# A change to a kernel

A Trainium2 kernel in Tile. Each change is traced through the code before it is run; then its result is given, and at the end why.

## The inputs

From the reference program:

~~~python
D_MODEL = 2048
BATCH = 1
SEQ = 512
DEPTH = 2
HEAD_DIM = 128
N_HEADS_A = D_MODEL // HEAD_DIM
N_KV_A = 4
ROT_DIM = HEAD_DIM // 4
IDX_HEADS = 16
IDX_DIM = 64
IDX_ROT = IDX_DIM // 4
TOPK_MAX = 256
N_HEADS_B = D_MODEL // HEAD_DIM
N_KV_B = 4
BLOCK_Q = 128
PLE_DIM = 256
ROPE_THETA = 500000.0
LN_EPS = 1e-5
N_A_LAYERS = DEPTH // 2
N_B_LAYERS = DEPTH - N_A_LAYERS
ALPHA = (2.0 * DEPTH) ** 0.25
BETA = (8.0 * DEPTH) ** -0.25
WIDTH_A = N_HEADS_A * HEAD_DIM
KVW_A = N_KV_A * HEAD_DIM
SPLITS_A = tuple(int(c) for c in np.cumsum([WIDTH_A, KVW_A, KVW_A, WIDTH_A, IDX_HEADS * IDX_DIM, IDX_DIM]))
COLS_A = WIDTH_A + 2 * KVW_A + WIDTH_A + IDX_HEADS * IDX_DIM + IDX_DIM + IDX_HEADS
WIDTH_B = N_HEADS_B * HEAD_DIM
KVW_B = N_KV_B * HEAD_DIM
kernel_name = "yoco_dsa_stickbreaking_deepnorm_ple"
_drawn_inputs = setup_inputs
def setup_inputs(seed: int = 0) -> dict:
    key = jax.random.key(seed)
    ks = jax.random.split(key, 12)
    nrm = jax.random.normal
    x = nrm(ks[0], (BATCH, SEQ, D_MODEL), jnp.float32)
    p = nrm(ks[1], (DEPTH, BATCH, SEQ, PLE_DIM), jnp.float32)
    positions = jnp.broadcast_to(jnp.arange(SEQ, dtype=jnp.int32)[None, :], (BATCH, SEQ))
    w_in_a = nrm(ks[2], (N_A_LAYERS, D_MODEL, COLS_A), jnp.float32) * D_MODEL ** -0.5
    w_o_a = nrm(ks[3], (N_A_LAYERS, WIDTH_A, D_MODEL), jnp.float32) * (WIDTH_A ** -0.5 * BETA)
    w_kv_b = nrm(ks[4], (D_MODEL, 2 * KVW_B), jnp.float32) * D_MODEL ** -0.5
    w_in_b = nrm(ks[5], (N_B_LAYERS, D_MODEL, 2 * WIDTH_B), jnp.float32) * D_MODEL ** -0.5
    w_o_b = nrm(ks[6], (N_B_LAYERS, WIDTH_B, D_MODEL), jnp.float32) * (WIDTH_B ** -0.5 * BETA)
    ln_g = 1.0 + 0.02 * nrm(ks[7], (DEPTH, D_MODEL), jnp.float32)
    ln_b = 0.02 * nrm(ks[8], (DEPTH, D_MODEL), jnp.float32)
    w_ple = nrm(ks[9], (DEPTH, PLE_DIM, D_MODEL), jnp.float32) * PLE_DIM ** -0.5
    w_ple_gate = nrm(ks[10], (DEPTH, D_MODEL, D_MODEL), jnp.float32) * D_MODEL ** -0.5
    return {"x": x, "p": p, "positions": positions, "w_in_a": w_in_a, "w_o_a": w_o_a,
            "w_kv_b": w_kv_b, "w_in_b": w_in_b, "w_o_b": w_o_b, "ln_g": ln_g, "ln_b": ln_b,
            "w_ple": w_ple, "w_ple_gate": w_ple_gate}
def setup_inputs(seed=0):
    import zlib
    import numpy as np
    out = dict(_drawn_inputs(seed))
    spreads = {}
    factors = {}
    for name, (base, spread) in spreads.items():
        noise = np.random.default_rng([zlib.crc32(name.encode()), seed]).standard_normal(out[name].shape)
        drawn = base * np.exp(spread * noise) if base else spread * noise
        out[name] = __import__('jax').numpy.asarray(drawn.astype(out[name].dtype))
    for name, factor in factors.items():
        out[name] = (out[name] * factor).astype(out[name].dtype)
    return out
~~~

## The kernel

This version passes the check below. Parts that the changes do not touch are left out, as marked.

~~~python
import math
from collections import deque
from contextlib import ExitStack
import concourse.bass as bass
import concourse.tile as tile
from concourse import mybir
from concourse._compat import with_exitstack
from concourse.masks import make_identity
F32 = mybir.dt.float32
F32R = mybir.dt.float32r
I32 = mybir.dt.int32
AF = mybir.ActivationFunctionType
# ... lines 13 to 15 left out
T = 512
H = T // 2
D = 2048
NK = D // 128
NSEL = 128
ALPHA = 4.0 ** 0.25
# ... lines 22 to 31 left out
TWO_PI_PARTS = []
# ... lines 33 to 37 left out
def run(gen):
    for _ in gen:
        pass
def steps(gen, n):
    for _ in range(n):
        next(gen, None)
# ... lines 44 to 75 left out
):
    nc = tc.nc
    pe = nc.tensor
    pinned = [False]
# ... lines 80 to 101 left out
    top = ctx.enter_context(tc.tile_pool(name="top", bufs=1))
    ctx.enter_context(tc.tile_pool(name="edge", bufs=1, side="right")).tile([128, 24], F32, name="edge")
    dram = ctx.enter_context(tc.tile_pool(name="dram", bufs=1, space=DRAM))
    psum = ctx.enter_context(tc.tile_pool(name="psum", bufs=1, space=PSUM))
    ctx.enter_context(tc.manual_schedule(engines={nc.tensor.engine}))
    def bank(i, name="ps"):
        return psum.tile([128, 512], F32, name=name, tag=f"bank{i}")
    def split(hi, lo, src, eng=dve):
        act.activation(hi, src, AF.Copy)
        eng.tensor_tensor(lo, src, hi.bitcast(F32), ALU.subtract)
# ... lines 112 to 122 left out
    F = [top.tile([128, 4, T], F32, name=f"f{c}") for c in range(4)]
    def fblock(n):
        return F[n // 4][:, n % 4]
# ... lines 126 to 131 left out
    def plain(kb):
        return XH[kb], XL[kb]
    units = []
    def add_job(src, c0, n=512, nk=NK, strassen=False):
        if n <= 128:
            units.extend((src.rearrange("(k p) n -> p k n", p=128)[:, k : k + 8, c0 : c0 + n],) for k in (0, 8))
            return
        step = nk // 2
        for k in range(step):
            a, b = (k, k + step) if strassen else (2 * k, 2 * k + 1)
            units.append((src, a, b, c0, n))
# ... lines 143 to 148 left out
    def next_raw():
        while sent[0] < len(units) and len(raws) < (6 if homes and sent[0] in kv_units else 3):
# ... lines 151 to 154 left out
                raw = top.tile([128, 2, 512], F32, name="raw", tag="raw", bufs=3)
# ... lines 156 to 163 left out
            else:
                src, a, b, c0, n = unit
                rows = src.rearrange("(k p) n -> p k n", p=128)
# ... lines 167 to 183 left out
    class Ahead:
        def __init__(self, items, n):
            self.items, self.n, self.waiting, self.rest = items, n, deque(), 0
        def prime(self):
            while len(self.waiting) < self.n:
                it = next(self.items, None)
                if it is None:
                    break
                self.waiting.append(it)
            return self
        def __next__(self):
            self.prime()
            if self.rest:
                self.rest -= 1
                return self.waiting.popleft()
            it = next(self.items, None)
            if it is not None:
                self.waiting.append(it)
            return self.waiting.popleft()
    class Fed:
# ... lines 204 to 206 left out
        def push(self):
            it = next(self.items, None)
            if it is not None:
                self.count += 1
                self.waiting.append(it)
        def __next__(self):
            return self.waiting.popleft()
    def weight_parts():
        return tuple(top.tile([128, 512], F32R, name=n, tag=n, bufs=3) for n in ("wh", "wl"))
    def plain_items(jobs):
        for n, nk in jobs:
            if n <= 128:
                for k in range(0, nk, 4):
                    if k % 8 == 0:
                        raw = next_raw()
                    parts = weight_parts()
                    four = [w[:, : 4 * n].rearrange("p (k n) -> p k n", k=4) for w in parts]
# ... lines 224 to 232 left out
    def first_items():
        for k2 in range(NK // 2):
# ... lines 235 to 246 left out
            for c in range(2):
# ... lines 248 to 250 left out
                for a in range(2):
                    wh, wl = weight_parts()
                    if k2 == c == 0:
                        cuts = ((NSEL, T), (0, H), (H, T)) if a == 0 else ((0, T),) * 2
                        for n, (lo, hi) in enumerate(cuts):
                            parts, src = (plain(a), x) if n == 0 else ((wh, wl), raw)
                            hp, lp = (part[:, lo:hi] for part in parts)
# ... lines 258 to 261 left out
                            dve.tensor_tensor(lp, src[:, a, lo:hi], hp.bitcast(F32), ALU.subtract)
                    else:
                        split(wh, wl, raw[:, a])
                    yield wh, wl
    def plain_stream(*jobs):
        return Ahead(plain_items(jobs), 2)
    def gemm_w(items, get, banks, n=512, order=range(NK)):
        for i, kb in enumerate(order):
            wh, wl = next(items)
            x = get(kb)
            for j, out in enumerate(banks):
                a, b = j * 128, min(n, (j + 1) * 128)
                mm3(out[: b - a], (wh[:, a:b], wl[:, a:b]), x, i == 0, i == len(order) - 1)
                yield
    PAIRED = [(c, k) for k in range(4) for c in (0, 1)] + [(c, k) for c in (0, 1) for k in range(4, 8)]
    def gemm_two(items, get, two):
        for c, k2 in PAIRED:
            for kb in (2 * k2, 2 * k2 + 1):
                wh, wl = next(items)
                for j, out in enumerate(two[c]):
                    a, b = j * 128, (j + 1) * 128
                    mm3(out, (wh[:, a:b], wl[:, a:b]), get(kb), kb == 0, kb == NK - 1)
                    yield
    def gemm_close(items, out):
        for kb in range(NK):
            wh, wl = (w[:, :128] for w in next(items))
            x = plain(kb)
            if kb < NK - 1:
                mm3(out, (wh, wl), x, kb == 0, kb == NK - 2)
                yield
                continue
            for t in (slice(0, H), slice(H, T)):
                xh, xl = (part[:, t] for part in x)
# ... lines 295 to 298 left out
    def gemm_x(items, get, banks):
        for kb in range(NK):
            w = next(items)
            xh, xl = get(kb)
            for t, out in enumerate(banks):
                s = slice(t * 128, (t + 1) * 128)
                mm3(out, (xh[:, s], xl[:, s]), w, kb == 0, kb == NK - 1)
                yield
    bg = deque()
    def paced(fn, *args):
        was, pinned[0] = pinned[0], True
        fn(*args)
        pinned[0] = was
    def strictly(fn, *args):
        was, pinned[0] = pinned[0], 2
        fn(*args)
        pinned[0] = was
    def one():
        paced(bg.popleft())
    def pumped_at(gen, when):
        for i, _ in enumerate(gen):
            if bg and i in when:
                one()
            yield
    def pumped(gen, every=1):
        for i, _ in enumerate(gen):
            if bg and i % every == 0:
                one()
            yield
# ... lines 328 to 342 stand in the diff
        ready = prepare(units[0])
        for u, n in enumerate(units, 1):
            q, two, st = ready or prepare(units[u - 1])
            s1, s2, s3, s4 = (st[:, :, i] for i in range(4))
            dve.tensor_tensor(s2, s1, two[1], ALU.subtract)
            dve.tensor_tensor(s4, two[3], s2, ALU.subtract)
            rows = n // 256
            for j in range(rows):
                wh = top.tile([128, 512], F32R, name="wh", tag="wh", bufs=3)
                wl = top.tile([128, 512], F32R, name="wl", tag="wl", bufs=3)
                sh = wp.tile([128, 4, 128], F32R, name="sh", tag="sh", bufs=3)
                sl = wp.tile([128, 4, 128], F32R, name="sl", tag="sl", bufs=3)
                qh, ql = (w.rearrange("p (b c) -> p b c", b=4)[:, 0:3] for w in (wh, wl))
                split(qh, ql, q[:, 1:4, j * 128 : (j + 1) * 128])
                split(sh, sl, st[:, j])
# ... lines 358 to 365 stand in the diff
        def temp():
            made[0] += 1
            return temps[made[0] % len(temps)]
        def parts(src):
            made[1] += 1
            if made[1] in (3, 5):
                pair = room[0].pop()
            elif made[1] < 5 or made[1] % 2 == 0:
                pair = weight_parts()
            else:
                pair = [
                    room[1].tile([128, 4, 128], F32R, name=n, tag=n, bufs=3).rearrange("p a n -> p (a n)")
                    for n in ("sh", "sl")
                ]
            split(*pair, src)
            return pair
        for k in range(8):
            raw = next_raw()
            for a in range(2):
                yield parts(raw[:, a])
        for _ in range(2):
            st = room[1].tile([128, 4 * H], F32, name="st", tag="st", bufs=2)
            temps.extend(st[:, n * T : (n + 1) * T] for n in range(2))
        for k in range(8):
            raw = next_raw()
            s3 = temp()
            dve.tensor_tensor(s3, raw[:, 0], raw[:, 1], ALU.subtract)
            yield parts(raw[:, 0])
            yield parts(s3)
        def sums():
            r0 = next_raw()
            r1 = next_raw()
            s1, s2, s4 = temp(), temp(), temp()
            dve.tensor_tensor(s1, r0[:, 1], r1[:, 1], ALU.add)
            dve.tensor_tensor(s2, s1, r0[:, 0], ALU.subtract)
            dve.tensor_tensor(s4, r1[:, 0], s2, ALU.subtract)
            return s2, s1, s4
        temps.extend(F[1][:, n] for n in (2, 3))
        ready = sums()
        for k in range(8):
            three = ready
            for n, src in enumerate(three):
                if n == 2 and k < 7:
                    ready = sums()
                yield parts(src)
    def gemm_quarters(items, products):
        for k in range(NK // 2):
            for get, outs in products:
                pinned[0] = True
                w = next(items)
                pinned[0] = False
                h, l = get(k)
                for j, out in enumerate(outs):
                    s = slice(j * 128, (j + 1) * 128)
                    mm3(out, (h[:, s], l[:, s]), w, k == 0, k == NK // 2 - 1)
                    yield
    def product_banks(first):
        return [bank((first + i) % 8, f"m{i}").rearrange("p (j t) -> p j t", j=2) for i in range(7)]
    def gemm_s(items, C3, M):
# ... lines 425 to 430 stand in the diff
                pinned[0] = True
                a11, a22, a12, s1, s2, s3, s4 = next(items)
                pinned[0] = False
                terms = ((a11, b11), (a12, b21), (s2, t2), (s3, t3), (s1, t1), (s4, b22), (a22, t4))
                for i, (a, b) in enumerate(terms):
                    first, final = (j == 0, j == 1) if rows == 2 else (i % 2 == 0, i % 2 == 1 or i == 6)
                    mm3(M[i][:, j], a, b, k == 0 and first, k == NK // 2 - 1 and final)
                    yield
    def quarter(x, i, j0=0, rows=2):
        j = j0 + rows * (i % 2 == 0)
        t = H * (i in (1, 2))
        return x[:, j : j + rows, t : t + H]
    def combine(wp, M, dst):
        m1, m2, m6, m7, m5, m3, m4 = M
        u = wp.tile([128, 2, H], F32, name="u", tag="u", bufs=1)[:, : m1.shape[1]]
        c11, c22, c12, c21 = (dst(i) for i in range(4))
        pinned[0] = True
        act.activation(u, m1, AF.Copy)
        act.activation(c21, m7, AF.Copy)
        act.activation(c22, m5, AF.Copy)
        dve.tensor_tensor(c11, m2, u, ALU.add)
        dve.tensor_tensor(u, m6, u, ALU.add)
        pinned[0] = False
        def onto(c):
            dve.tensor_tensor(c, c, u, ALU.add)
        paced(dve.tensor_tensor, c12, m3, c22, ALU.add)
        return [
            lambda: dve.tensor_tensor(c22, c22, c21, ALU.add),
# ... lines 459 to 464 stand in the diff
        c11, c22, c12, c21 = (dst(i) for i in range(4))
        pinned[0] = True
        act.activation(u, m1, AF.Copy)
        for out, a, b, op in (
            (c11, m2, u, ALU.add),
            (u, m6, u, ALU.add),
            (c21, m7, u, ALU.add),
            (c22, m5, c21, ALU.add),
            (c12, m5, u, ALU.add),
            (c12, m3, c12, ALU.add),
            (c21, c21, m4, ALU.subtract),
        ):
            last = dve.tensor_tensor(out, a, b, op)
        pinned[0] = False
        return last.ins
    def build_plain(k):
        for n in (k, k + 8):
            split(*plain(n), fblock(n))
    def stream_sums(k, tf, t1, C3):
        x0, x1 = fblock(k), fblock(k + 8)
        b21, b22 = x1[:, 0:H], x1[:, H:T]
        def sums():
            dve.tensor_tensor(t1, x0[:, H:T], x0[:, 0:H], ALU.subtract)
            dve.tensor_tensor(tf[:, 1], b22, x0[:, H:T], ALU.subtract)
            dve.tensor_tensor(tf[:, 0], b22, t1, ALU.subtract)
            dve.tensor_tensor(tf[:, 2], tf[:, 0], b21, ALU.subtract)
# ... lines 491 to 515 stand in the diff
        spots.extend(big[:, 2 * n : 2 * n + 2].rearrange("p a t -> p (a t)") for n in range(3 * k))
        return [(big[:, n : n + 3], big[:, n + 3 : n + 6]) for n in range(0, 6 * k, 6)]
    PAIRS = [n for k in range(8) for n in (k, k + 8)]
    for k in range(8):
        units.append((xT, 2 * k, 2 * k + 1, 0, T))
        units.extend((w_in_a, 2 * k, 2 * k + 1, c, 512) for c in (C_IQ, C_K))
    add_job(w_in_a, C_IK, 80)
    add_job(w_in_a, C_IQ + 512)
    add_job(w_in_a, C_V)
    for g in range(4):
        add_job(w_in_a, C_Q + g * 512)
    for g in range(4):
        add_job(w_in_a, C_G + g * 512)
    PARTS = [512, 512, 512, 256, 256]
    LAST_PARTS = [512, 512, 512, 256, 128, 128]
    BLOCKS = (
        ((0, 1, 2, 3), (8, 9, 10, 11), (4, 5, 12, 13), (6, 14), (7, 15)),
        ((0, 1, 2, 3), (4, 5, 6, 7), (8, 9, 10, 11), (12, 13), (14,), (15,)),
    )
    def add_parts(src, parts, first=0):
# ... lines 536 to 543 stand in the diff
        units.extend((w_ple_gate[layer], 2 * k, 2 * k + 1, BLOCKS[layer][c][0] * 128, 512) for c, k in PAIRED)
        if layer:
            add_parts(w_ple_gate[layer], LAST_PARTS, 2)
        else:
            for i in (2, 3, 4):
                add_job(w_ple_gate[layer], (BLOCKS[layer][i][0] * 128,), PARTS[i], strassen=i == 4)
    add_finish(0, w_o_a)
    kv_rows = w_kv_b.rearrange("(k p) (a n) -> k p a n", p=128, a=2)
    for k in (*range(8, NK), *range(8), *PAIRS):
        kv_units.add(len(units))
        units.append((kv_rows[k],))
    for g in range(4):
        add_job(w_in_b, g * 512, strassen=True)
    x2 = dram.tile([D, T], F32, name="x2")
    for k in (4, 5, 6, None, 7, None, 0, 1, 2, 3):
        if k is None:
            first = 4 * (units[-1][1] == 14)
            units.append((x2.rearrange("(k p) t -> p k t", p=128)[:, first : first + 4, H:T],))
        else:
            units.append((w_in_b, 2 * k, 2 * k + 1, D, 512))
    for g in range(1, 4):
        add_job(w_in_b, D + g * 512)
    add_finish(1, w_o_b)
    def rope_tables(wk, Ct, St, inv, sgn, posf):
# ... lines 568 to 571 left out
        reduce = [
            lambda part=part: dve.scalar_tensor_tensor(ang, kk, -part, ang, ALU.mult, ALU.add) for part in TWO_PI_PARTS
        ]
        last = [
            lambda: dve.tensor_scalar(ang, ang, lim, -lim, ALU.min, ALU.max),
            lambda: act.activation(St, ang, AF.Sin, scale=sgn),
            lambda: act.activation(kk, ang, AF.Sin, scale=0.5),
            lambda: dve.tensor_tensor(Ct, kk, kk, ALU.mult),
            lambda: dve.tensor_scalar(Ct, Ct, -2.0, 1.0, ALU.mult, ALU.add),
        ]
        return [
            lambda: dve.tensor_scalar(ang, posf, inv, None, ALU.mult),
            lambda: dve.tensor_scalar(kk, ang, 1.0 / (2.0 * math.pi), None, ALU.mult),
            lambda: dve.tensor_scalar(kk, kk, magic, None, ALU.add),
            lambda: dve.tensor_scalar(kk, kk, -magic, None, ALU.add),
# ... lines 587 to 590 left out
    def spare(name, first=4):
        spin[0] = (spin[0] + 1) % 3
        return bank(first + spin[0], name)
    def mm_banks(name):
        return [bank(j, name) for j in range(4)]
    ss = tc.tile_pool
    pa_ = ExitStack()
    pa = pa_.enter_context(ss(name="pa", bufs=1))
    am = [pa.tile([128, 128 * (i + 1)], F32, name=f"am{i}") for i in range(4)]
    pq_ = ExitStack()
    pq = pq_.enter_context(ss(name="pq", bufs=1))
    Cq = pq.tile([128, T], F32, name="Cq")
    Sq = pq.tile([128, T], F32, name="Sq")
    def all_items():
        yield from first_items()
        yield from plain_items([(80, NK), *[(512, NK)] * 10])
    items = Ahead(all_items(), 2)
    pi_ = ExitStack()
    ip = pi_.enter_context(ss(name="pi", bufs=1, side="right"))
# ... lines 610 to 664 left out
    banks = late_banks((4, 5, 6, 7))
    kbanks = mm_banks("k")
    gemm = first_pair((banks, kbanks))
    steps(gemm, 48)
    gemm = pumped(gemm, 2)
# ... lines 670 to 677 left out
    ps = bank(4, "ik")
    run(pumped(gemm_w(items, plain, [ps], 80)))
    drain()
# ... lines 681 to 692 left out
    banks = late_banks(range(4))
    gemm = gemm_w(items, late_plain, banks)
# ... lines 695 to 703 left out
    def index_scores():
        for i in range(1, 4):
            w = 128 * (i + 1)
            for h in range(16):
                ps = spare("isc", 0)
                st = stacks[h][:, (i - 1) * 128 : i * 128]
# ... lines 710 to 724 left out
    banks = [bank(b, "v") for b in (4, 5, 6, 7)]
    interleave(index_scores(), 48, pumped(gemm_x(items, plain, banks)), 40, lead=22)
    drain()
# ... lines 728 to 739 left out
    def rope(heads, packed):
# ... lines 741 to 745 left out
        def back(h):
            rows = slice(32 * h, 32 * h + 32)
# ... lines 748 to 751 left out
        bg.append(lambda g=g: split(*K[g], KF[g]))
# ... lines 753 to 767 left out
        bg.append(lambda i=i: bg.extendleft(reversed(topk(i))))
# ... lines 769 to 771 left out
        banks = [bank(b + 4 * (g % 2), "q") for b in range(4)]
# ... lines 773 to 780 left out
    drain()
    Q = split_queries(0)
    for piece in pieces:
        piece()
    pq_.close()
    pb_ = ExitStack()
    pb = pb_.enter_context(ss(name="pb", bufs=1))
    def attend(g, Q):
        d = slice(g * 128, (g + 1) * 128)
        P = {}
        def scores(i):
# ... lines 792 to 795 left out
            for h in range(4):
                ps = spare("s")
                mm3(ps[:, :w], [q[:, s] for q in Q[h]], [k[:, :w] for k in K[g]], True, True)
                p = P[i][:, h, :w]
                mx, nm, rs, ri = (sm[:, h, j : j + 1] for j in range(4))
                dve.tensor_tensor_reduce(p, ps[:, :w], am[i], 1.0, GONE, ALU.add, ALU.max, mx)
                dve.tensor_scalar(nm, mx, -HSCALE, None, ALU.mult)
                act.activation(p, p, AF.Exp, bias=nm, scale=HSCALE, accum_out=rs)
                dve.reciprocal(ri, rs)
                dve.tensor_scalar(p, p, ri, None, ALU.mult)
                yield
        def apply(i):
            po = bank(7, "o")
            ready = []
            def values(kb, parts):
                mm3(po, [v[:, d] for v in V[kb]], parts, kb == 0, kb == i)
            for kb in range(i + 1):
# ... lines 813 to 815 left out
                parts = tuple(pb.tile([128, 512], F32R, name=f"p{x}", tag=f"p{x}", bufs=2) for x in "hl")
                split(*parts, pt)
# ... lines 818 to 821 left out
                ready.append((kb, parts))
            values(*ready.pop())
            act.activation(F[g][:, :, i * 128 : (i + 1) * 128], po.rearrange("p (h q) -> p h q", h=4), AF.Copy)
            yield
        yield from scores(0)
        for i in range(4):
            following = scores(i + 1) if i < 3 else iter(())
            if i == 0:
                for _ in range(2):
                    next(following)
                    yield
            yield from merge(following, apply(i))
    for g in range(4):
        banks = mm_banks("g")
        interleave(attend(g, Q), 36, gemm_w(items, plain, banks), 50 - 6 * (g == 0), lead=8 + 6 * (g == 0))
        if g < 3:
            Q = split_queries(g + 1)
        for h in range(4):
            sg = pb.tile([128, T], F32, name="sg", tag="sg", bufs=3)
            act.activation(sg, banks[h], AF.Silu)
            dve.tensor_tensor(F[g][:, h], F[g][:, h], sg, ALU.mult)
    pb_.close()
    pkv_.close()
    pa_.close()
    kv_room = []
# ... lines 847 to 865 stand in the diff
            return parts
        def total(parts, b, between):
            h, l = parts
            ps = bank(b, "sum")
            pe.matmul(ps, neg, h, start=True, stop=False)
            steps(between, 1)
            pe.matmul(ps, neg, l, start=False, stop=True)
            return ps
        def square(n):
            if n == 0:
                act.activation(Qs, fblock(n), AF.Square)
                return
            sq = lp.tile([128, T], F32, name="sq", tag="sq", bufs=2)
# ... lines 879 to 936 stand in the diff
        for j, b in enumerate(banks):
            bg.append(lambda n=12 + j, b=b: onto(n, b))
            bg.append(lambda n=12 + j: moments(n))
        banks, gemm = gemm_part(wo, 3, 256, (2, 3), 2)
        steps(gemm, 28)
        raw = next_raw()
        PT = []
        for a in range(2):
            h, l = (lp.tile([128, T], F32R, name=f"pt{x}{a}") for x in "hl")
            split(h, l, raw[:, a])
            PT.append((h, l))
        pitems = plain_stream(*[(512, 2)] * 4).prime()
        run(gemm)
        drain()
        act.activation(cen, cen, AF.Copy, scale=0.25)
# ... lines 952 to 959 stand in the diff
        def embed(c, where):
            banks = [bank(b, "pe") for b in where]
            yield from gemm_w(pitems, PT.__getitem__, banks, order=range(2))
            for j in range(4):
                act.activation(E[4 * c + j], banks[j], AF.Copy)
        run(embed(0, (4, 5, 6, 7)))
        second = embed(1, (0, 1, 2, 3))
        steps(second, 2)
        yps = total(s_parts, 4, second)
        dm, va, sd = S, Qs, cen
        steps(second, 2)
        qps = total(q_parts, 5, second)
        dve.scalar_tensor_tensor(dm, yps, -1.0 / D, cen, ALU.mult, ALU.subtract)
        dve.tensor_tensor(va, dm, dm, ALU.mult)
        dve.scalar_tensor_tensor(va, qps, -1.0 / D, va, ALU.mult, ALU.subtract)
        variance = dve.tensor_scalar(va, va, 1.0e-5, None, ALU.add)
        act.activation(rs, va, AF.Abs_reciprocal_sqrt)
# ... lines 977 to 983 stand in the diff
        run(embed(2, (6, 7, 0, 1)))
        fourth = embed(3, (2, 3, 4, 5))
        steps(fourth, 4)
        parts = LAST_PARTS if layer else PARTS
        gitems = plain_stream(*[(n, NK) for n in parts]).prime()
        def scaled(n):
            dve.tensor_tensor(fblock(n), fblock(n), rs, ALU.mult)
# ... lines 991 to 997 stand in the diff
            act.activation(hi, y, AF.Identity, **affine)
            act.activation(y, y, AF.Identity, **affine)
            dve.tensor_tensor(lo, y, hi.bitcast(F32), ALU.subtract)
        scaled(0)
        scaled(1)
        normalise(0)
        steps(fourth, 2)
        paced(normalise, 1)
        run(fourth)
        two = [[bank(b, f"g{c}") for b in where] for c, where in enumerate(((6, 7, 0, 1), (2, 3, 4, 5)))]
        gemm = gemm_two(gitems, plain, two)
        steps(gemm, 4)
        for k in range(2, NK):
            paced(normalise, k)
# ... lines 1012 to 1017 stand in the diff
            places = deque((S, rs))
            if not layer:
                kv_room.append([[ep.tile([128, T], F32R, name=f"e{x}{n}") for x in "hl"] for n in range(2)])
            def gated(n, b, t=slice(0, T)):
                if layer:
                    sg = ep.tile([128, T], F32, name="sg", tag="sg", bufs=4)[:, t]
                else:
                    places.rotate(1)
                    sg = places[0]
                act.activation(sg, b[:, t], AF.Sigmoid)
                dve.tensor_tensor(sg, sg, E[n][:, t], ALU.mult)
                dve.tensor_tensor(fblock(n)[:, t], fblock(n)[:, t], sg, ALU.add)
            def store(n, k, t=slice(0, T)):
                rows = last[n * 128 : (n + k) * 128, t].rearrange("(j p) t -> p j t", p=128)
                nc.sync.dma_start(rows, F[n // 4][:, n % 4 : n % 4 + k, t])
            def close(n, b):
                for t in (slice(0, H), slice(H, T)):
                    gated(n, b, t)
                    store(n, 1, t)
            banks = two[0]
            plan = list(zip(parts[1:], ((2, 3, 4, 5), (6, 7, 0, 1), (4, 5), (2, 3)))) + [(0, ())]
            if layer:
                plan[3:] = [(128, (0,)), (128, (1,)), (0, ())]
            for c, (n, where) in enumerate(plan):
                part = BLOCKS[layer][c]
                for j, b in enumerate(banks):
                    if len(banks) == 1:
                        bg.append(lambda n=part[j], b=b: close(n, b))
                        continue
                    bg.append(lambda n=part[j], b=b: gated(n, b))
                    if j % 2 and part[j - 1] + 1 == part[j]:
                        bg.append(lambda n=part[j - 1]: store(n, 2))
                    elif j % 2:
                        bg.extend(lambda n=n: store(n, 1) for n in part)
                bg.extend(early.get(c, ()))
                if not n:
                    break
                if c:
                    banks = [bank(b, "g") for b in where]
                    order = range(NK) if layer or c < 3 else PAIRS
                    gemm = gemm_close(gitems, banks[0]) if where == (1,) else gemm_w(gitems, plain, banks, n, order)
                else:
                    banks = two[1]
                gemm = pumped(gemm, 4 if n == 512 else 2)
                if c == 3:
                    steps(gemm, 14 if layer else 6)
                    ahead(gemm)
                run(gemm)
                drain()
            drain()
        fp_.close()
    kitems = Ahead(kv_items(kv_room), 2)
    pc_ = ExitStack()
    TF, T1, C3 = [], [], []
    shared = []
    def first_sums(E8):
        shared.extend(E8)
        for k in (4, 3):
            C3.extend(c3_tiles(pc_.enter_context(tc.tile_pool(name=f"pc{k}", bufs=1)), k))
        flat, first = (e.rearrange("p n t -> p (n t)") for e in E8)
        TF.extend(flat[:, n : n + 3 * H].rearrange("p (i t) -> p i t", i=3) for n in (0, 2 * T))
        T1.extend(first[:, n * H : (n + 1) * H] for n in range(8))
        return {c: [piece for k in ks for piece in sums_of(k)] for c, ks in ((1, range(4)), (2, (4, 5)), (3, (6,)))}
    def half_build(n, first):
        t = slice(first, first + H)
# ... lines 1083 to 1115 left out
    C3.extend(c3_tiles(pc_.enter_context(tc.tile_pool(name="pc1", bufs=1)), 1))
# ... lines 1117 to 1125 left out
        act.activation(qh, src, AF.Copy, scale=HSCALE)
        dve.scalar_tensor_tensor(ql, src, HSCALE, qh.bitcast(F32), ALU.mult, ALU.subtract)
    with tc.tile_pool(name="sp", bufs=1) as sp:
# ... lines 1129 to 1135 left out
        c11, c12, c21, c22 = Kf[:, 0:2], Kf[:, 2:4], Vf[:, 0:2], Vf[:, 2:4]
# ... lines 1137 to 1146 left out
        items = kitems
        items.n, items.rest = 6, 2
        paced(items.prime)
        items.n = 4
# ... lines 1151 to 1157 left out
        m2, m4 = pair(5, "m2"), pair(7, "m4")
# ... lines 1159 to 1175 left out
        m1, m7 = pair(1, "m1"), pair(3, "m7")
# ... lines 1177 to 1185 left out
        m6, m5, m3 = pair(5, "m6"), pair(7, "m5"), pair(1, "m3")
        gemm = gemm_quarters(items, ((summed(0), m6), (half(0, H), m5), (half(8, H), m3)))
        steps(gemm, 42)
        pinned[0] = True
        items = strassen_stream([512] * 4, sp).prime()
        pinned[0] = False
# ... lines 1192 to 1202 left out
        def turn_keys(g):
            s = slice(g * 128, (g + 1) * 128)
            ps = bank(1, "kt")
# ... lines 1206 to 1208 left out
        for n, dst in enumerate(F):
            M = product_banks(3 - n)
# ... lines 1211 to 1217 left out
            drain()
# ... lines 1219 to 1247 left out
    class Sticks:
# ... lines 1249 to 1278 left out
        def high(self, u):
            i, kb = self.units[u]
            z, sp = self.state[u]
            if kb < i:
                total = self.total.pop(i)
                if kb % 2:
                    dve.tensor_tensor(sp[0:1], sp[0:1], total[0:1], ALU.add)
                else:
                    rows = slice(96, 128)
# ... lines 1288 to 1290 left out
            if kb:
                rows = self.totals(kb)
                self.total[i, kb] = px.tile([128, 512], F32, name="t", tag="t", bufs=3)
# ... lines 1294 to 1300 left out
        def weights(self, u):
# ... lines 1302 to 1307 left out
            if kb:
                rows = self.totals(kb)
                total = self.total[i] = self.total.pop((i, kb))
# ... lines 1311 to 1389 left out
    banks = mm_banks("g")
    items = Fed(items)
    gemm = gate_first(banks)
# ... lines 1393 to 1403 left out
    for g in range(4):
# ... lines 1405 to 1416 left out
        def close(h):
            sg = work()
            act.activation(sg, banks[h], AF.Silu)
            dve.tensor_tensor(F[g][:, h], F[g][:, h], sg, ALU.mult)
# ... lines 1421 to 1434 left out
def kernel(x, p, positions, w_in_a, w_o_a, w_kv_b, w_in_b, w_o_b, ln_g, ln_b, w_ple, w_ple_gate):
# ... lines 1436 to 1452 left out
    ln = np.stack([np.asarray(ln_g), np.asarray(ln_b)]).reshape(2, 2, NK, 128)
    order = np.arange(T).reshape(4, 128)
    order[1::2] = order[1::2, ::-1].copy()
    order = order.ravel()
    lay = np.ascontiguousarray
    ln = np.stack([np.asarray(ln_g), np.asarray(ln_b)]).reshape(2, 2, NK, 128)
# ... lines 1459 to 1473 left out
    args = [
        nc.dram_tensor(n, a.shape, mybir.dt.from_np(a.dtype), kind="ExternalInput").ap() for n, a in ins.items()
    ]
    args.append(nc.dram_tensor("out_0_dram", (D, T), F32, kind="ExternalOutput").ap())
# ... lines 1478 to 1481 left out
~~~

## The check

Each version is built for the chip and then run in the instruction-level simulator with its race detector on. The run must end, and the outputs must be finite and agree with the reference within bounds. A version can fail by a data race, a semaphore race, a deadlock, NaN or inf, wrong values, a read of memory that it has not written, or a refusal by the build. The simulator fills memory that was never written with NaN and refuses most reads of bytes that still belong to an earlier tile. Tile gives a tile its slot at its first write; tiles of one tag take their slots in the order in which the code first writes them, while other ready work may be reordered; a deadlock over slots is found when the kernel is built.

## Change 1, to the kernel above

~~~diff
--- before.py
+++ after.py
@@ -328,15 +328,17 @@
     def drain():
         while bg:
             one()
-    def strassen_items(widths, wp):
+    def strassen_items(widths, wp, places=None):
         units = [n for n in widths for _ in range(NK // 2)]
+        made = [0]
         def prepare(n):
+            made[0] += 1
             raw = next_raw()
             rows = n // 256
             q = raw.rearrange("p a (b n) -> p (a b) n", b=2)
             two = [q[:, i].rearrange("p (j c) -> p j c", j=rows) for i in range(4)]
-            st = wp.tile([128, 4 * H], F32, name="st", tag="st", bufs=2)[:, : 2 * n]
-            st = st.rearrange("p (j i c) -> p j i c", j=rows, i=4)
+            st = places[made[0] % 2] if places else wp.tile([128, 4 * H], F32, name="st", tag="st", bufs=2)
+            st = st[:, : 2 * n].rearrange("p (j i c) -> p j i c", j=rows, i=4)
             dve.tensor_tensor(st[:, :, 0], two[0], two[2], ALU.add)
             dve.tensor_tensor(st[:, :, 2], two[1], two[0], ALU.subtract)
             return q, two, st
@@ -358,8 +360,8 @@
                 if j == rows - 1 and u < len(units):
                     ready = prepare(units[u]) if u % 8 != 1 else None
                 yield [(qh[:, i], ql[:, i]) for i in range(3)] + [(sh[:, i], sl[:, i]) for i in range(4)]
-    def strassen_stream(widths, wp):
-        return Ahead(strassen_items(widths, wp), 2)
+    def strassen_stream(widths, wp, places=None):
+        return Ahead(strassen_items(widths, wp, places), 2)
     def kv_items(room):
         made = [0, 0]
         temps = [F[0][:, n] for n in (2, 3)]
@@ -425,6 +427,8 @@
         rows = M[0].shape[1]
         for k in range(NK // 2):
             b11, t1 = ((XH[k][:, s], XL[k][:, s]) for s in (slice(0, H), slice(H, T)))
+            if C3[k][0].shape[1] == 4:
+                t1 = tuple(part[:, 3] for part in C3[k])
             b21, b22 = ((XH[k + 8][:, s], XL[k + 8][:, s]) for s in (slice(0, H), slice(H, T)))
             t2, t3, t4 = ((C3[k][0][:, i], C3[k][1][:, i]) for i in range(3))
             for j in range(rows):
@@ -459,6 +463,22 @@
             lambda: dve.tensor_tensor(c21, c21, m4, ALU.subtract),
             *(lambda c=c: onto(c) for c in (c12, c21, c22)),
         ]
+    def combine_onto(uv, M, x):
+        m1, m2, m6, m7, m5, m3, m4 = M
+        u, v = uv[:, 0:2], uv[:, 2:4]
+        c11, c22, c12, c21 = (quarter(x, i) for i in range(4))
+        pinned[0] = True
+        act.activation(u, m1, AF.Copy)
+        dve.scalar_tensor_tensor(c11, c11, ALPHA, m1, ALU.mult, ALU.add)
+        dve.tensor_tensor(c11, m2, c11, ALU.add)
+        dve.tensor_tensor(u, m6, u, ALU.add)
+        dve.tensor_tensor(v, m7, u, ALU.add)
+        dve.scalar_tensor_tensor(c22, c22, ALPHA, m5, ALU.mult, ALU.add)
+        dve.scalar_tensor_tensor(c12, c12, ALPHA, m5, ALU.mult, ALU.add)
+        dve.tensor_tensor(c12, m3, c12, ALU.add)
+        dve.scalar_tensor_tensor(c21, c21, ALPHA, m4, ALU.mult, ALU.subtract)
+        pinned[0] = False
+        return [lambda c=c, w=w: dve.tensor_tensor(c, c, w, ALU.add) for c, w in ((c12, u), (c21, v), (c22, v))]
     def combine_last(wp, M, dst):
         m1, m2, m6, m7, m5, m3, m4 = M
         u = wp.tile([128, 2, H], F32, name="u", tag="u", bufs=1)
@@ -491,25 +511,6 @@
         return [sums, lambda: split(*C3[k], tf)]
     def turn_first(k, t1):
         split(XH[k][:, H:T], XL[k][:, H:T], t1)
-    def first_chunk(gemm, TF, T1, C3, stream):
-        for k in range(8):
-            if k < 7:
-                if k > 0:
-                    paced(build_plain, k + 1)
-            else:
-                items = stream().prime()
-            steps(gemm, 4)
-            if k < 4:
-                for piece in stream_sums(k + 4, TF[k % 2], T1[k + 4], C3):
-                    paced(piece)
-                    steps(gemm, 2)
-            else:
-                steps(gemm, 4)
-            if k:
-                paced(turn_first, k - 1, T1[k - 1])
-        run(gemm)
-        turn_first(7, T1[7])
-        return items
     spots = []
     def c3_tiles(wp, k):
         big = wp.tile([128, 6 * k, H], F32R, name=f"c{k}")
@@ -536,8 +537,11 @@
         for i, n in enumerate(parts):
             if i >= first:
                 add_job(src, sum(parts[:i]), n)
+    SEVENS = (1,)
     def add_finish(layer, w_o):
-        add_parts(w_o, PARTS)
+        for c in range(3):
+            add_job(w_o, c * 512, strassen=c == 0 or c in SEVENS)
+        add_parts(w_o, PARTS, 3)
         add_job(pT[layer], 0, nk=2)
         for c in range(4):
             add_job(w_ple[layer], c * 512, nk=2)
@@ -847,19 +851,13 @@
     def finish_layer(layer, resid, last, keep, early, ahead):
         def chunk_rows(src, c):
             return src[c * 512 : (c + 1) * 512, :].rearrange("(j p) t -> p j t", p=128)
-        E8 = [
-            kept.enter_context(tc.tile_pool(name=f"e{i}{layer}", bufs=1, side="right")).tile([128, 4, T], F32, name=f"E{i}")
-            for i, kept in enumerate(keep)
-        ]
-        fp_ = ExitStack()
-        fp = fp_.enter_context(tc.tile_pool(name=f"fp{layer}", bufs=1, side="right"))
-        E = {n: e[:, j] for e, part in zip(E8, BLOCKS[layer]) for j, n in enumerate(part)}
-        E.update({n: fp.tile([128, T], F32, name=f"e{n}") for part in BLOCKS[layer][2:] for n in part})
-        S = fp.tile([128, T], F32, name="S")
-        rs = fp.tile([128, T], F32, name="rs")
-        lp_ = ExitStack()
-        lp = lp_.enter_context(tc.tile_pool(name=f"ln{layer}", bufs=1, side="right"))
-        Qs, cen = (lp.tile([128, T], F32, name=n) for n in ("Qs", "cen"))
+        op_, os_ = ExitStack(), ExitStack()
+        op = op_.enter_context(tc.tile_pool(name=f"op{layer}", bufs=1))
+        So, cen = (op.tile([128, T], F32, name=n) for n in ("So", "cen"))
+        uv = op.tile([128, 4, H], F32, name="uv")
+        os = os_.enter_context(tc.tile_pool(name=f"os{layer}", bufs=1))
+        four = [os.tile([128, 8, H], F32R, name=f"c{k}") for k in range(8)]
+        four = [(c[:, 0:4], c[:, 4:8]) for c in four]
         def parts_of(src):
             parts = tuple(lp.tile([128, T], F32R, name=n, tag=n, bufs=2) for n in ("th", "tl"))
             split(*parts, src)
@@ -879,58 +877,104 @@
             act.activation(sq, fblock(n), AF.Square)
             dve.tensor_tensor(Qs, Qs, sq, ALU.add)
         def moments(n):
-            dve.tensor_tensor(S, S, fblock(n), ALU.add)
+            dve.tensor_tensor(So, So, fblock(n), ALU.add)
             square(n)
         def centre(n):
             dve.tensor_tensor(fblock(n), fblock(n), cen, ALU.subtract)
             square(n)
-        def centre_block(n):
-            dve.tensor_tensor(fblock(n), fblock(n), dm, ALU.subtract)
+        def centre_block(n, by):
+            dve.tensor_tensor(fblock(n), fblock(n), by, ALU.subtract)
         def centred_residual(n):
             y = fblock(n)
             dve.scalar_tensor_tensor(y, y, ALPHA, cen, ALU.mult, ALU.subtract)
         def onto(n, b):
             dve.tensor_tensor(fblock(n), fblock(n), b, ALU.add)
-        wo = plain_stream(*[(512, NK)] * 3, *[(256, NK)] * 2).prime()
-        split(*plain(0), fblock(0))
-        banks = [bank(b, "o0") for b in (4, 5, 6, 7)]
-        gemm = gemm_w(wo, plain, banks)
-        for k in range(NK):
-            if k < NK - 1:
-                paced(split, *plain(k + 1), fblock(k + 1))
-            steps(gemm, 4)
-            if k % 4 == 3:
-                nc.sync.dma_start(F[k // 4], chunk_rows(resid, k // 4))
-        run(gemm)
-        tc.keep_in_program_order(act.preload_act_table_set("abs_reciprocal_sqrt_and_small"))
         def first_onto(j, b):
             y = F[0][:, j]
             dve.scalar_tensor_tensor(y, y, ALPHA, b, ALU.mult, ALU.add)
         def sum_first(j):
-            if j == 1:
-                dve.tensor_tensor(S, F[0][:, 0], F[0][:, 1], ALU.add)
-            elif j:
-                dve.tensor_tensor(S, S, F[0][:, j], ALU.add)
-        for j in range(4):
-            bg.append(lambda j=j, b=banks[j]: first_onto(j, b))
-            bg.append(lambda j=j: sum_first(j))
+            dve.tensor_tensor(So, F[0][:, 0] if j == 1 else So, F[0][:, j], ALU.add)
+        def sums(k):
+            x0, x1 = fblock(k), fblock(k + 8)
+            b21, b22 = x1[:, 0:H], x1[:, H:T]
+            dve.tensor_tensor(uv[:, 3], x0[:, H:T], x0[:, 0:H], ALU.subtract)
+            dve.tensor_tensor(uv[:, 1], b22, x0[:, H:T], ALU.subtract)
+            dve.tensor_tensor(uv[:, 0], b22, uv[:, 3], ALU.subtract)
+            dve.tensor_tensor(uv[:, 2], uv[:, 0], b21, ALU.subtract)
+        def fetch(*rows):
+            for c in rows:
+                nc.sync.dma_start(F[c], chunk_rows(resid, c))
+        wo = plain_stream((512, NK)).prime()
+        build_plain(0)
+        banks = [bank(b, "o0") for b in (4, 5, 6, 7)]
+        gemm = gemm_w(wo, plain, banks, order=PAIRS)
+        for k in range(8):
+            if k < 7:
+                paced(build_plain, k + 1)
+            steps(gemm, 4)
+            paced(sums, k)
+            if k == 7:
+                places = [F[3].rearrange("p a t -> p (a t)")[:, n : n + 2 * T] for n in (0, 2 * T)]
+                wo = strassen_stream([512] * len(SEVENS), os, places).prime()
+            steps(gemm, 2)
+            paced(split, *four[k], uv)
+            steps(gemm, 2)
+            if k == 3:
+                fetch(0, 2)
+        fetch(1)
+        run(gemm)
+        tc.keep_in_program_order(act.preload_act_table_set("abs_reciprocal_sqrt_and_small"))
+        for j, b in enumerate(banks):
+            paced(first_onto, j, b)
+        bg.extend(lambda j=j: sum_first(j) for j in range(1, 4))
+        for c in SEVENS:
+            M = product_banks(3 - c)
+            gemm = pumped(gemm_s(wo, four, M), 9)
+            if c == 1:
+                steps(gemm, 42)
+                parts = weight_parts()
+                paced(split, *parts, So)
+                steps(gemm, 6)
+                ps = total(parts, 1, gemm)
+                paced(lambda: act.activation(cen, ps, AF.Copy, scale=-1.0 / 512.0))
+            if c == SEVENS[-1]:
+                steps(gemm, 100 - 49 * (c == 1))
+                wo = plain_stream(*[(512, NK)] * (2 - len(SEVENS)), *[(256, NK)] * 2).prime()
+            run(gemm)
+            drain()
+            bg.extend(combine_onto(uv, M, F[c]))
+        os_.close()
+        fetch(3)
+        E8 = [
+            kept.enter_context(tc.tile_pool(name=f"e{i}{layer}", bufs=1, side="right")).tile([128, 4, T], F32, name=f"E{i}")
+            for i, kept in enumerate(keep)
+        ]
+        fp_ = ExitStack()
+        fp = fp_.enter_context(tc.tile_pool(name=f"fp{layer}", bufs=1, side="right"))
+        E = {n: e[:, j] for e, part in zip(E8, BLOCKS[layer]) for j, n in enumerate(part)}
+        E.update({n: fp.tile([128, T], F32, name=f"e{n}") for part in BLOCKS[layer][2:] for n in part})
+        S = fp.tile([128, T], F32, name="S")
+        rs = fp.tile([128, T], F32, name="rs")
+        lp_ = ExitStack()
+        lp = lp_.enter_context(tc.tile_pool(name=f"ln{layer}", bufs=1, side="right"))
+        Qs = lp.tile([128, T], F32, name="Qs")
         def gemm_part(stream, c, n, where, every):
             banks = [bank(b, f"o{c}") for b in where]
             return banks, pumped(gemm_w(stream, plain, banks, n), every)
-        for c, where in ((1, (0, 1, 2, 3)), (2, (4, 5, 6, 7))):
-            banks, gemm = gemm_part(wo, c, 512, where, 3)
-            if c == 1:
-                steps(gemm, 36)
-                ps = total(parts_of(S), 7, gemm)
-                act.activation(cen, ps, AF.Copy, scale=-1.0 / 512.0)
-                bg.extend(lambda n=n: centre(n) for n in range(4))
-            bg.extend(lambda n=n: centred_residual(n) for n in range(4 * c, 4 * c + 4))
-            run(gemm)
-            drain()
-            for j, b in enumerate(banks):
-                bg.append(lambda n=4 * c + j, b=b: onto(n, b))
-                bg.append(lambda n=4 * c + j: moments(n))
-        banks, gemm = gemm_part(wo, 3, 256, (0, 1), 2)
+        bg.extend(lambda n=n: centre(n) for n in range(4))
+        for c in SEVENS:
+            for n in range(4 * c, 4 * c + 4):
+                bg.append(lambda n=n: centre_block(n, cen))
+                bg.append(lambda n=n: moments(n))
+        where = (5, 6)
+        bg.extend(lambda n=n: centred_residual(n) for n in range(8, 12))
+        banks, gemm = gemm_part(wo, 2, 512, (1, 2, 3, 4), 2)
+        run(gemm)
+        drain()
+        for j, b in enumerate(banks):
+            bg.append(lambda n=8 + j, b=b: onto(n, b))
+            bg.append(lambda n=8 + j: moments(n))
+        banks, gemm = gemm_part(wo, 3, 256, where, 2)
         bg.extend(lambda n=n: centred_residual(n) for n in range(12, 16))
         run(gemm)
         drain()
@@ -952,8 +996,8 @@
         for j, b in enumerate(banks):
             onto(14 + j, b)
         for j in range(2):
-            dve.tensor_tensor(S, S, fblock(14 + j), ALU.add)
-        s_parts = parts_of(S)
+            dve.tensor_tensor(So, So, fblock(14 + j), ALU.add)
+        s_parts = parts_of(So)
         for j in range(2):
             square(14 + j)
         q_parts = parts_of(Qs)
@@ -977,7 +1021,7 @@
         run(second)
         with tc.issue_after(variance.ins):
             for n in range(2):
-                centre_block(n)
+                centre_block(n, dm)
         dve.tensor_tensor(sd, rs, rs, ALU.mult)
         dve.scalar_tensor_tensor(sd, sd, -0.5, va, ALU.mult, ALU.mult)
         dve.scalar_tensor_tensor(rs, sd, 1.5, rs, ALU.add, ALU.mult)
@@ -991,7 +1035,7 @@
         def normalise(n):
             y = fblock(n)
             if n > 1:
-                centre_block(n)
+                centre_block(n, dm)
                 scaled(n)
             affine = dict(bias=lnc[:, 1, layer, n : n + 1], scale=lnc[:, 0, layer, n : n + 1])
             hi, lo = plain(n)
@@ -1012,6 +1056,7 @@
             steps(gemm, 5)
         steps(gemm, 22)
         lp_.close()
+        op_.close()
         tc.keep_in_program_order(nc.scalar.preload_act_table_set("sigmoid_and_others"))
         early = early(E8)
         with tc.tile_pool(name=f"pe{layer}", bufs=1, side="right") as ep:
~~~

### Trace

1. Hunks in order.
- `strassen_items`/`strassen_stream`: optional `places` replaces the `st` tiles.
- `first_chunk` is removed.
- `gemm_s`: `t1` comes from slot 3 when `C3[k][0].shape[1] == 4`.
- New `combine_onto(uv, M, x)`.
- `add_finish`: w_o columns 0 and 512 are fetched in pairs (k, k+8), column 1024 plainly, then the two 256 parts.
- `finish_layer`: new left pools `op` (`So`, `cen`, `uv`) and `os` (`four`, `sh`, `sl`). Chunk 1 becomes seven products in banks 2..7 and 0, with the mean in bank 1. E, S, rs and Qs are opened later, and o2/o3 move to banks 1..4 and 5, 6.
- `So` replaces `S` as the sum, `centre_block` takes `by`, and `op_.close()` follows `lp_.close()`.

2. Raw order. `add_job(w_o, 0, strassen=True)` sends (k, k+8). `plain_items` gives a=0 then a=1, so its items are 0,8,1,9,...,7,15, which is `PAIRS` as passed in `order=PAIRS`. Chunk 1 is also paired and is read by `strassen_stream`. Chunk 2 is plain and read in `range(NK)`. `add_parts(w_o, PARTS, 3)` begins at column 1536 with 256, then 256, matching `[(256, NK)] * 2`. Counts are 16, 16, 16, 16, 16 row blocks, so the order agrees.

3. First gemm, by hand. Before it, `build_plain(0)` writes parts 0 and 8. At k=0, `build_plain(1)` runs, 4 steps take kb 0, `sums(0)` fills `uv`, 2+2 steps take kb 8, and `split(*four[0], uv)` falls between. At k=3, kb 3 and 11 are used; `build_plain(4)` has read blocks 4 and 12, and `sums(3)` blocks 3 and 11. `fetch(0, 2)` overwrites blocks 0..3 and 8..11, whose last readers have been traced already. At k=7, `sums(7)` reads blocks 7 and 15 before `places` over F[3] is first written and before `fetch(1)`. Are any old bytes wanted later? Chunk 2 reads XH/XL only, and those are not altered here: `t1` lives in `four`.

4. Algebra of sums. `uv[:,3]` = b12-b11 = t1, `uv[:,1]` = b22-b12 = t3, `uv[:,0]` = b22-t1 = t2, `uv[:,2]` = t2-b21 = t4. `gemm_s` takes i=0,1,2 as t2,t3,t4 and slot 3 as t1. Each half of a `four` tile is [128,4,256], so the shape test is true; `c3_tiles` gives 3, so it is false for the old users. `split` over [128,4,256] has equal shapes on both sides.

5. `combine_onto`. Required: c11=m1+m2, u=m1+m6, v=u+m7, c12=u+m5+m3, c21=v-m4, c22=v+m5, each plus ALPHA times the residual. The lines give c11·A+m1+m2; c22·A+m5 then +v; c12·A+m5+m3 then +u; c21·A-m4 then +v. These match `combine_last`. Each DVE instruction has one PSUM tensor input, which respects the Trainium skill's PSUM rule that a second one reads as zeros. Outputs are fp32 in SBUF. m1 is read by ACT and by DVE from one bank; both accesses are tile-tracked, so the bank dependency orders them. `quarter(x, 0)` is rows 2:4, t 0:H. a11 is `q[:,1]`, the second column half, so the placement is consistent.

6. `places`. F[3] flattened is 2048 floats; slices at 0 and 1024 hold `2*n` = 1024 each. `made` runs 1,2,..8, alternating slices 1,0,1,0. Does prepare(u+1) overwrite a live st? It uses the other slice, and the slice of u-1 has had its last split emitted. This is the depth of the former `bufs=2`. `fetch(3)` comes after all of them, tracked as a write after reads.

7. Slots of `wh`/`wl` (3). At k=7 after 60 steps, plain item 14 is finished and 15 waits; two primed Strassen items take the slots of 13 and 14. In chunk 1, 42 steps end item 5 (7 yields each); 6 and 7 wait, and `weight_parts()` takes slot 5. The next pop creates item 8 while 6, 7 and the sum parts are live. Can this block? Item 8 waits for item 6's matmuls. PE order is six of item 6, the h matmul, the seventh of item 6, then the l matmul. Both sum parts are split before item 8 on ACT and DVE, and item 6 was written earlier. No matmul up to the release needs item 8.

8. Second prime. 42+6+1+51 = 100 steps: item 14 has done 2 of 7 and 15 waits, all 16 made. New N0 takes slot 13. N1 needs 14's slot; 14's remaining five products need only parts already written and their own product banks. Progress is assured here too. `sh`/`sl` gain no extra tile.

9. Mean. `bg` holds three `sum_first`, pumped at i=0, 9 and 18, all before step 42, so the split of `So` sees the whole sum. j=1 initialises `So`. Bank 1 is not among 2..7,0, so `start=True` there clears nothing live. `first_onto` evacuates banks 4..7 before m6, m7, m5 and m3 reuse them.

10. Statistics order. The three `combine_onto` pieces are queued before `centre(0..3)`; then come `centre_block(n, cen)` and `moments(n)` in turn for each n in 4..7. `centre(0)` writes `Qs` before any add. F[0] enters `So` uncentred and F[1] centred, exactly as before. The queue of 19 fits the 32 pumps of chunk 2. o2's banks 1..4 reuse the evacuated sum and m1, m2, m6. o3 in 5, 6 follows the evacuations of m7 and m5, and is drained before `embed(0)`.

11. Lifetimes. `S` is first written as `dm`, read by `centre_block(n, dm)`, and stays in `fp`. `cen` as `sd` is last read in computing `rs`, before `op_.close()`. That close precedes `early(E8)`, which opens left pools, so the left stack is in order. Local functions name `lp` and `Qs`, but their first calls come after those assignments.

12. Space in bytes during `os`: `four` 8×8192=65536, `sh`/`sl` 6×2048=12288, `op` 2048+2048+4096=8192: 86016. F is 32768, raw 12288, wh/wl 12288, and XH/XL taken as 32 tiles of 2048 make 65536: 122880. The sum is 208896 against about 212,800, leaving about 3,900 for `edge` (96) and small constants, some in omitted lines. E, S, rs and ln are closed in this span. No overflow follows, but this cannot be completed. Callers of the removed `first_chunk` could stand only in omitted lines; no printed line calls it.

13. Weighing: no printed line gives a fault. The riskiest new access is `st` inside F[3], closed by its creation after `paced(sums, k)` at k=7 and by `fetch(3)` after the gemm. The extra wh/wl pair is closed by the PE order in step 7. The remaining risk is the narrow space margin. The expected result is a pass.

Verdict before the run: it passes the check (chance of passing: 77 in 100).

### Result

The version passed the check. It also gave the right result on a Trainium2 chip.

## Why change 1 passed

A near version deadlocked:

~~~text
DeadlockException: Deadlock detected!
Tile raw_6178 (needed by I-6179, InstDMACopy from kernel.py::180) is waiting for a slot of tag 'raw' (without tag= or offset=, a tile's tag is its name) of pool 'top' (bufs=3); all of that tag's slots are held by raw_5976, raw_6042, raw_6106.
Tile wh_6150 (needed by I-6152, InstActivation from kernel.py::93) is waiting for a slot of tag 'wh' (without tag= or offset=, a tile's tag is its name) of pool 'top' (bufs=3); all of that tag's slots are held by wh_6069, wh_6098, wh_6133.
If the tiles on a line above must be live at the same time, raise bufs= for their tag or give some of them another tag.
[cut]
~~~

From that version to this one:

~~~diff
--- before.py
+++ after.py
@@ -919,4 +919,5 @@
             steps(gemm, 2)
             paced(split, *four[k], uv)
+            steps(gemm, 2)
             if k == 3:
                 fetch(0, 2)
@@ -931,11 +932,12 @@
             gemm = pumped(gemm_s(wo, four, M), 9)
             if c == 1:
-                steps(gemm, 45)
+                steps(gemm, 42)
                 parts = weight_parts()
                 paced(split, *parts, So)
+                steps(gemm, 6)
                 ps = total(parts, 1, gemm)
                 paced(lambda: act.activation(cen, ps, AF.Copy, scale=-1.0 / 512.0))
             if c == SEVENS[-1]:
-                steps(gemm, 100 - 45 * (c == 1))
+                steps(gemm, 100 - 49 * (c == 1))
                 wo = plain_stream(*[(512, NK)] * (2 - len(SEVENS)), *[(256, NK)] * 2).prime()
             run(gemm)
~~~

The easiest place to break is the extra `wh`/`wl` pair for the mean, since those tags have three slots.

With `steps(gemm, 42)`, six items of seven yields are finished. Only items 6 and 7 are live, so `weight_parts()` takes item 5's slot. Item 8 appears in `steps(gemm, 6)`. `total` then issues the h matmul, item 6's seventh product and the l matmul, none of which needs item 8.

The near version used `steps(gemm, 45)`. That pops item 6, and so creates item 8, before `weight_parts()`. Items 6, 7 and 8 hold all three slots. Item 6 still owes four products, and all four stand behind the h matmul of `total`, one of them between its two matmuls and three after both. The h matmul needs the waiting pair, and the last of the four products is the last reader of item 6's `wh` and `wl`, so the wait is circular.

Counting three matmuls per product, the ids likely match. `wh_6069` to `wh_6098` is 29, one item. The step to `wh_6133` is 35, one item with its raw fetch and sums. The step to `wh_6150` is 17, item 8's eight tiles and instructions plus nine matmuls. The rule comes from the code's `bufs=3`, its PE order and the message.

The trace in hindsight. The forecast was right. Step 7 decided it: 42 = 6 × 7, items 6 and 7 wait, the pair takes item 5's slot, and the matmul order up to the release does not need item 8. Step 8 recounts too: 42+6+1+51 = 100 = 14 × 7 + 2. Step 12 rests on left-out lines for the constants, though its sum of 208896 is right; the result settles that the pools fit. It also settles step 12's doubt about callers of the removed `first_chunk` as far as this build reaches them. The trace did not test a request for the pair after item 6 has been popped and before its seventh product, which is the case of the near version.

To carry over. When a change borrows a slot of a streamed weight tag in the middle of a gemm, count the items created ahead at that exact step. Check that the slot's old holder has its last matmul before the first matmul that needs the borrowed tile.
